# A change to a kernel

A Trainium2 kernel in raw Bass. Each change is traced through the code before it is run; then its result is given, and at the end why.

## The inputs

From the reference program:

~~~python
D_MODEL = 1024
BATCH = 1
SEQ = 128
DEPTH = 1
DEC_BATCH = 1
DEC_SEQ = 512
PAST_LEN = 256
GRID_W = 64
H_Q = 8
H_KV = 2
HD = 128
ROPE_F = HD // 4
ROPE_THETA = 10000.0
Q_BLOCK = 128
D_INNER = 2 * D_MODEL
SSD_P = 64
H_SSD = D_INNER // SSD_P
SSD_G = 8
SSD_N = 128
CONV_K = 5
CHUNK = 128
D_FF = 4 * D_MODEL
ALPHA = (2.0 * DEPTH) ** 0.25
BETA = (8.0 * DEPTH) ** -0.25
EPS = 1e-6
Q_DIM = H_Q * HD
KV_DIM = H_KV * HD
BC_DIM = SSD_G * SSD_N
XBC_DIM = D_INNER + 2 * BC_DIM
DT_DIM = 2 * H_SSD
GATE_DIM = 2 * D_MODEL
IN_DIM = Q_DIM + 2 * KV_DIM + D_INNER + XBC_DIM + DT_DIM + GATE_DIM
SPLIT_IDX = [Q_DIM, Q_DIM + KV_DIM, Q_DIM + 2 * KV_DIM, Q_DIM + 2 * KV_DIM + D_INNER,
             Q_DIM + 2 * KV_DIM + D_INNER + XBC_DIM, Q_DIM + 2 * KV_DIM + D_INNER + XBC_DIM + DT_DIM]
kernel_name = "hybrid_gqa_ssd_diffusion_prefix_step"
~~~

The reference program's inputs, by name, type and shape:

~~~text
x_prompt: float32 [1, 128, 1024]
x_sample: float32 [1, 512, 1024]
cache_k: float32 [1, 1, 256, 2, 128]
cache_v: float32 [1, 1, 256, 2, 128]
state_ssd: float32 [1, 1, 2, 32, 64, 128]
c: float32 [1, 1024]
c_ctx: float32 [1024]
w_mod: float32 [1, 1024, 6144]
b_mod: float32 [1, 6144]
w_in: float32 [1, 1024, 9792]
q_norm: float32 [1, 128]
k_norm: float32 [1, 128]
conv_w: float32 [1, 5, 4096]
conv_b: float32 [1, 4096]
a_log: float32 [1, 2, 32]
dt_bias: float32 [1, 2, 32]
d_skip: float32 [1, 32]
ssd_norm: float32 [1, 2048]
w_attn_o: float32 [1, 1024, 1024]
w_ssd_o: float32 [1, 2048, 1024]
w_out: float32 [1, 1024, 1024]
ln1_g: float32 [1, 1024]
ln1_b: float32 [1, 1024]
w_mlp1: float32 [1, 1024, 4096]
b_mlp1: float32 [1, 4096]
w_mlp2: float32 [1, 4096, 1024]
b_mlp2: float32 [1, 1024]
ln2_g: float32 [1, 1024]
ln2_b: float32 [1, 1024]
~~~

## The kernel

This version passes the check below. Parts that the changes do not touch are left out, as marked.

~~~python
import math
from contextlib import ExitStack, contextmanager
import concourse.bass as bass
from concourse import mybir
F32 = mybir.dt.float32
F32R = mybir.dt.float32r
ACT = mybir.ActivationFunctionType
ALU = mybir.AluOpType
AX = mybir.AxisListType
P = 128
D = 1024
KT = D // P
CTX, LAT, PAST = 128, 512, 256
NT = (CTX + LAT) // P
HQ, HKV, HD = 8, 2, 128
DI = 2 * D
NH, SP_ = 32, 64
NG, NS = 8, 128
R = NH // NG
# ... lines 20 to 26 left out
C_Z = HQ * HD + 2 * HKV * HD
C_XBC = C_Z + DI
C_DT = C_XBC + XBC
C_G = C_DT + 2 * NH
TP = CTX + 2 + LAT + 2
HALF = TP // 2
NCONV = CTX + 2 + LAT
BW = 256
GC = 32
K_ID, K_LE, K_GE, K_GT, K_LT, K_ONE, K_COS, K_SIN = (P * n for n in (0, 1, 2, 3, 4, 5, 6, 10))
# ... lines 37 to 40 left out
def tok(t):
    return 0 if t == 0 else 2 + t * P
def count(sem, step=1, start=0):
    return {"sem": sem, "step": step, "base": start, "k": 0, "round": None, "per": 0}
def value(c, back=0):
    v = c["step"] * (c["base"] + c["k"] - back)
    assert v > 0, "a wait stands where there is something to wait for"
    return v if c["round"] is None else c["round"] * (c["per"] * c["step"]) + v
# ... lines 49 to 70 left out
def build(nc, a, outs):
# ... lines 72 to 86 left out
    with ExitStack() as ctx:
        def sb(n, shape, dt=F32):
            return ctx.enter_context(nc.sbuf_tensor(n, shape, dt))
        def sem(n):
            return ctx.enter_context(nc.semaphore(n))
        raw = sb("raw", [P, 2, KT, BW])
        whi = sb("whi", [P, 2, KT, BW], F32R)
        wlo = sb("wlo", [P, 2, KT, BW], F32R)
        hh = sb("hh", [P, KT, TP], F32R)
        hl = sb("hl", [P, KT, TP], F32R)
# ... lines 97 to 110 left out
        A0 = -(-nc.sbuf_base // 64) * 64
# ... lines 112 to 114 left out
        ident = cst[:, K_ID:K_ID + P]
# ... lines 116 to 130 left out
        xin = c0(NT, D)
# ... lines 132 to 145 left out
        c2 = Carve(c1.at)
# ... lines 147 to 149 left out
        nrow = c2(2, HD)
        ms = c2(NT, 2)
        kout = c2(HKV * HD)
        wdt = c2(KT, 2 * NH)
# ... lines 154 to 168 stand in the diff
        hF = c5(NH, SP_)
# ... lines 170 to 178 left out
        ee = c5(2, 2, R, P)
        cbm = c5(2, NG, P)
        tq = c5(8, SP_)
        assert c5.at <= AR - 11 * 1024
        c5.at = AR - 11 * 1024
# ... lines 184 to 200 left out
        c4.at = c5x - DI
        pT = c4(2, (LAT + PAST) // P, LAT)
        assert c4.at <= AR - 11 * 1024
        c4.at = AR - 11 * 1024
# ... lines 205 to 207 left out
        c4.at = AR - 6400
# ... lines 209 to 216 left out
        c6.at = 2 * YW
# ... lines 218 to 226 left out
        xo = c8(NT, D)
# ... lines 228 to 233 left out
        c7.at = 4 * KT * BW
# ... lines 235 to 242 left out
        acc = ctx.enter_context(nc.psum_tensor("acc", [P, 4, 512], F32))
        tp = ctx.enter_context(nc.psum_tensor("tp", [P, 4, 512], F32))
        pair_of = lambda n: (acc if n % 4 < 2 else tp)[:, 2 * (n % 2):2 * (n % 2) + 2]
        turned_at = lambda t, k: (tp[:, 2 * (t % 2) + k // 4] if t < NT - 1 else acc[:, 1 + 2 * (k // 4)])[:, (k % 4) * P:(k % 4 + 1) * P]
# ... lines 247 to 253 stand in the diff
            acst_ok acs_out kcr_in kct_out rot_ok
# ... lines 255 to 267 left out
        W = lambda ap: ap.rearrange("(k p) n -> p k n", p=P)
        w_mod, w_in = W(a["w_mod"][0]), W(a["w_in"][0])
# ... lines 270 to 286 left out
        N_ZP, N_GP = DI // BW * NT, 2 * (2 * D // P)
        F_CTX, F_CTX_G, F_H0, F_BACK = 4, [2, 2, 2, 2, 2, 2, 1, 1], 6, 1
        F_LAT = [3, 3, 3, 3]
        F_LAT_G = [1, 0, 1, 0, 1, 1, 0, 1]
# ... lines 291 to 310 left out
        def _(sp):
            sp.dma_start(cst[:, 0:K_COS], a["consts"][:, 0:K_COS]).then_inc(s["rows_in"], 16)
            cw = a["conv_w"][0].rearrange("t (c p) -> (t c) p", p=P)
            rows = lambda ap: ap.rearrange("o (c p) -> (o c) p", p=P)
            sp.dma_start(prow[:, 0], cw[0:P]).then_inc(s["rows_in"], 16)
            sp.dma_start(prow[0:32, 1], cw[P:160]).then_inc(s["rows_in"], 16)
            sp.dma_start(prow[32:64, 1], rows(a["conv_b"])).then_inc(s["rows_in"], 16)
            sp.dma_start(prow[64:80, 1], rows(a["ssd_norm"])).then_inc(s["rows_in"], 16)
            sp.dma_start(prow[80:112, 1], rows(a["b_mlp1"])).then_inc(s["rows_in"], 16)
            sp.dma_start(prow[0:48, 2], rows(a["b_mod"])).then_inc(s["rows_in"], 16)
            sp.dma_start(prow[0:8, 3], a["c_ctx"].rearrange("(c p) -> c p", p=P)).then_inc(s["rows_in"], 16)
            sp.dma_start(prow[8:16, 3], rows(a["c"])).then_inc(s["rows_in"], 16)
            raws, mraws = pair("raw_in"), pair("mraw_in")
            lo, mod_used = count(s["lo_done"]), count(s["mod_used"])
            step(mod_used, KT)
            def load(slot, src):
# ... lines 327 to 339 stand in the diff
            for b in range(2):
                sp.dma_start(mraw[:, b], w_mod[:, :, (8 + b) * BW:(9 + b) * BW]).then_inc(mraws[b]["sem"], step(mraws[b]))
                step(mod_used)
            sp.dma_start(wdt, w_in[:, :, C_DT:C_DT + 2 * NH]).then_inc(s["dt_in"], 16)
            sp.dma_start(dtb, a["dt_bias"].rearrange("o a h -> o (a h)")[0].partition_broadcast(P)).then_inc(s["dt_in"], 16)
            sp.dma_start(alg, a["a_log"].rearrange("o a h -> o (a h)")[0].partition_broadcast(P)).then_inc(s["dt_in"], 16)
# ... lines 346 to 350 left out
                        sp.wait_ge(lo["sem"], value(lo, 2))
# ... lines 352 to 354 left out
                    sp.wait_ge(mod_used["sem"], value(mod_used, 2))
                    sp.dma_start(mraw[:, b], w_mod[:, :, bass.ds(i * (2 * BW) + (10 + b) * BW, BW)]).then_inc(mraws[b]["sem"], step(mraws[b]))
# ... lines 357 to 361 left out
                            sp.wait_ge(lo["sem"], value(lo, 2))
                        load(b, src[:, :, bass.ds(i * (2 * BW) + (col + b * BW), BW)])
            def block(src, col, b):
                step(lo)
                sp.wait_ge(lo["sem"], value(lo, 2))
                load(b % 2, src[:, :, col + b * BW:col + (b + 1) * BW])
            for b in range(2):
                block(w_in, C_Q, b)
            sp.dma_start(nrow[:, 0], a["q_norm"][0].partition_broadcast(P)).then_inc(s["norm_in"], 16)
            sp.dma_start(nrow[:, 1], a["k_norm"][0].partition_broadcast(P)).then_inc(s["norm_in"], 16)
            for b in range(2, 4):
                block(w_in, C_Q, b)
            sp.wait_ge(s["dt_act"], 1)
            hk = lambda ap: ap[0, 0].rearrange("(t p) h d -> p t (h d)", p=P)
            sp.dma_start(kcr, hk(a["cache_k"])).then_inc(s["kcr_in"], 16)
            for c in pair("nat_out"):
                step(c, 2 * (RX + RB))
                sp.wait_ge(c["sem"], value(c))
            for c in pair("conv_out"):
                step(c, 2 * 2 * (RB + RC))
                sp.wait_ge(c["sem"], value(c))
# ... lines 383 to 387 left out
                sp.dma_start(flat(bnx[b]), bn_d[c]).then_inc(bnin[b]["sem"], step(bnin[b]))
                sp.dma_start(flat(xs[b]), xs_d[c]).then_inc(xsin[b]["sem"], step(xsin[b]))
            def b_in(c):
                sp.dma_start(btx, bct_d[c][:, 0:NG]).then_inc(s["bt_in"], 16)
            def c_in(c, b):
                sp.dma_start(ctx_t[b], bct_d[c][:, NG:]).then_inc(ctin[b]["sem"], step(ctin[b]))
# ... lines 394 to 405 left out
            def weights(n):
                for p in range(pieces["k"], pieces["k"] + n):
                    b = block_done(p)
                    if b is None:
                        continue
                    if b + 4 < DI // BW:
                        block(w_in, C_Z, b + 4)
                    elif b + 4 < DI // BW + 2 * D // BW:
                        block(w_in, C_G, b + 4 - DI // BW)
                    elif b + 4 < DI // BW + 2 * D // BW + 4:
                        block(w_ao, 0, b + 4 - DI // BW - 2 * D // BW)
                step(pieces, n)
# ... lines 418 to 447 left out
                        sp.wait_ge(z["sem"], value(z))
# ... lines 449 to 474 left out
                sp.wait_ge(c["sem"], value(c))
# ... lines 476 to 494 left out
                sp.wait_ge(c["sem"], value(c))
            gat_in = pair("gat_in")
            def gate_in(k):
                sp.dma_start(gat[:, k % 2], g_d[k]).then_inc(gat_in[k % 2]["sem"], step(gat_in[k % 2]))
# ... lines 499 to 512 left out
                    sp.wait_ge(lo["sem"], value(lo, 2))
# ... lines 514 to 521 left out
                sp.wait_ge(c["sem"], value(c))
# ... lines 523 to 530 left out
                        sp.wait_ge(lo["sem"], value(lo, 2))
# ... lines 532 to 543 left out
                    sp.wait_ge(lo["sem"], value(lo, 2))
# ... lines 545 to 549 left out
                        sp.wait_ge(lo["sem"], value(lo, 2))
# ... lines 551 to 554 left out
                        sp.wait_ge(lo["sem"], value(lo, 2))
# ... lines 556 to 559 left out
                        sp.wait_ge(lo["sem"], value(lo, 2))
# ... lines 561 to 567 left out
                    sp.wait_ge(lo["sem"], value(lo, 2))
# ... lines 569 to 572 left out
                    sp.wait_ge(lo["sem"], value(lo, 2))
                load(b % 2, w_2[:, 3 * KT:4 * KT, b * BW:(b + 1) * BW])
            sp.wait_ge(lo["sem"], value(lo, 1))
# ... lines 576 to 590 left out
                po.wait_ge(turned["sem"], due(turned))
                po.dma_start(dst, nst[:, u]).then_inc(nat_out[u]["sem"], step(nat_out[u]))
            def store_conv(u, g):
                po.wait_ge(silu["sem"], due(silu))
                to = bct_d[:, :, g]
                po.dma_start(to[0], cvs[:, u, 0:P]).then_inc(conv_out[u]["sem"], step(conv_out[u]))
                po.dma_start(to[1:NT].rearrange("c p o t -> p c (o t)"),
                                                cvs[:, u, 2 + P:NCONV].rearrange("p (c t) -> p c t", t=P)).then_inc(conv_out[u]["sem"], step(conv_out[u]))
# ... lines 599 to 615 left out
                    po.wait_ge(copied["sem"], due(copied))
                    po.dma_start(qkt_d[h], qts[:, h % 2]).then_inc(qo[h % 2]["sem"], step(qo[h % 2]))
# ... lines 618 to 627 left out
            po.wait_ge(free["sem"], value(free))
# ... lines 629 to 647 left out
                            po.wait_ge(free["sem"], value(free))
                            po.dma_start(z_d.rearrange("t p c -> p t c")[:, part, b * BW:(b + 1) * BW],
                                         zst[:, part]).then_inc(z["sem"], step(z))
# ... lines 651 to 653 left out
                        po.wait_ge(free["sem"], value(free))
                        po.dma_start(g_d[u], gst[:, u % 2]).then_inc(go[u % 2]["sem"], step(go[u % 2]))
# ... lines 656 to 683 left out
                po.wait_ge(free["sem"], due(free))
                po.dma_start(m1_d[n], ast[:, n % 2]).then_inc(ao[n % 2]["sem"], step(ao[n % 2]))
            for c in ao:
                po.wait_ge(c["sem"], value(c))
# ... lines 688 to 696 left out
        def _(pe):
            lo, ready, free = count(s["lo_done"]), count(s["acc_ready"]), count(s["acc_free"])
            mod_used = count(s["mod_used"])
            turned, tfree, silu = count(s["turned"]), count(s["turned_free"]), count(s["conv_silu"])
            mcopied = count(s["mod_copied"])
            def mul(out, l, r, first=True, last=True):
                return pe.matmul(out, l, r, start=first, stop=last)
# ... lines 704 to 714 left out
            def mod_rows(n):
                r = MOD_ORDER[n]
                pe.wait_ge(s[f"mod_in{r}"], 16)
                mod_groups(mod0[:, r], acc[:, r % 4, r // 4 * BW:(r // 4 + 1) * BW]).then_inc(mod_used["sem"], step(mod_used))
            def mod_turn(p):
                pe.wait_ge(s["mod_rows"], p + 1)
                for m in range(2):
                    for b in range(2):
                        last = mul(modp(p)[:, m, b], mrow0(p)[:, (2 * m + b) * P:(2 * m + b + 1) * P], pick[:])
                last.then_inc(s["mod_cols"], 1)
            def turn_x(p):
                if p == 0:
                    pe.wait_ge(s["xn_ok"], NT)
                for k in (2 * p, 2 * p + 1):
                    if p:
                        pe.wait_ge(s[f"x_free{k % 2}"], p)
                    late, early = x_bank(k)
                    for t in range(NT):
                        last = pe.transpose(late[:, (t - 1) * P:t * P] if t else early, xin[:, t, k * P:(k + 1) * P], ident)
# ... lines 734 to 745 stand in the diff
                        pe.wait_ge(rows, k + 1)
                    for w, m in ((whi, mh), (whi, ml), (wlo, mh)):
                        for half in range(2):
# ... lines 749 to 752 left out
            def t_unit(slot, sub, u, mh, ml, rows=None):
                step(free)
                if some(free, 2):
                    pe.wait_ge(free["sem"], value(free, 2))
                t_pass(slot, sub, u, mh, ml, rows=rows).then_inc(ready["sem"], step(ready))
# ... lines 758 to 762 left out
                        pe.wait_ge(free["sem"], value(free, 2))
# ... lines 764 to 767 left out
                    last.then_inc(ready["sem"], step(ready))
            def turn_tile(n):
                pe.wait_ge(silu["sem"], due(silu))
                step(tfree)
                if some(tfree, 1):
                    pe.wait_ge(tfree["sem"], value(tfree, 1))
# ... lines 774 to 776 left out
                last.then_inc(turned["sem"], step(turned))
            def mod_turned():
                pe.wait_ge(mrows["sem"], due(mrows))
                step(mcopied)
                pe.wait_ge(mcopied["sem"], value(mcopied, 1))
                out = tp[:, 3, 0:8].rearrange("p (b c) -> p b c", c=2)
                for j in range(4):
                    last = mul(out[:, j], mrow[:, j * P:(j + 1) * P], pick[:])
                last.then_inc(mcols["sem"], step(mcols))
            def xbc_round(turning, begun=True, kept=True):
                for n in range(4):
                    if n % 2 == 0:
                        pe.wait_ge(lo["sem"], due(lo))
# ... lines 790 to 796 left out
                for b in range(2):
                    pe.wait_ge(mraws[b]["sem"], due(mraws[b]))
                    mod_groups(mraw[:, b], tp[:, 2, b * BW:(b + 1) * BW]).then_inc(mod_used["sem"], step(mod_used))
# ... lines 800 to 806 left out
                xbc_round(True)
# ... lines 808 to 823 stand in the diff
                    for b in range(2):
                        pe.wait_ge(lo["sem"], due(lo))
                        n_block(b, mh, ml)
            def qkv_block(n):
                pe.wait_ge(lo["sem"], due(lo))
                n_block(n % 2, hh, hl)
            turned, tfree = count(s["qk_turned"]), count(s["qk_copied"])
            def turn_heads(n):
# ... lines 832 to 834 left out
                    pe.wait_ge(tfree["sem"], value(tfree, 2))
                for h in range(2):
                    for t in range(NT):
                        dst = tp[:, 2 * h + 1, 0:P] if t == 0 else tp[:, 2 * h, (t - 1) * P:t * P]
                        last = pe.transpose(dst, rot[:, n % 2, t, h * HD:(h + 1) * HD], ident)
                    last.then_inc(turned["sem"], step(turned))
# ... lines 841 to 847 stand in the diff
            for j, (f, b) in enumerate(((K_LE, K_GE), (K_GT, K_LT), (K_ONE, K_ONE))):
                o = tp[:, 1 + j, 0:NT * 2 * NH].rearrange("p (t h) -> p t h", t=NT)
                mul(o[:, :, 0:NH], mask(f), dta[:, :, 0:NH])
# ... lines 851 to 857 left out
            pe.wait_ge(s["dt_dve"], 4)
# ... lines 859 to 867 left out
            pe.wait_ge(tfree["sem"], value(tfree))
# ... lines 869 to 877 left out
            last.then_inc(turned["sem"], step(turned))
            step(tfree)
            pieces = count(s["acc_ready"])
            def z_tile(p):
                slot, t, u = p // NT % 2, p % NT, p % 2
                if t == 0:
                    pe.wait_ge(lo["sem"], due(lo))
                step(free)
                pe.wait_ge(free["sem"], value(free, 2))
# ... lines 887 to 890 left out
                last.then_inc(ready["sem"], step(ready))
            def gate_piece(n):
                unit, half = n // 2, n % 2
                slot, sub = unit // 2 % 2, unit % 2
                if n % 4 == 0:
                    pe.wait_ge(lo["sem"], due(lo))
                step(free)
                pe.wait_ge(free["sem"], value(free, 2))
# ... lines 899 to 903 left out
                last.then_inc(ready["sem"], step(ready))
            def fill(n):
                for p in range(pieces["k"], pieces["k"] + n):
                    if p < N_ZP:
                        z_tile(p)
                    else:
                        gate_piece(p - N_ZP)
                step(pieces, n)
# ... lines 912 to 916 left out
                pe.wait_ge(btin["sem"], due(btin))
                pe.wait_ge(ctin[b]["sem"], due(ctin[b]))
                if some(qok):
                    pe.wait_ge(qok["sem"], value(qok))
                for g in range(NG):
                    last = mul(tp[:, g // 4, (g % 4) * P:(g % 4 + 1) * P], btx[:, g], ctx_t[b][:, g])
                last.then_inc(cbr["sem"], step(cbr))
# ... lines 924 to 926 left out
                        pe.wait_ge(hbin[q // 2]["sem"], due(hbin[q // 2]))
                    step(car)
                    if some(car, 1):
                        pe.wait_ge(car["sem"], value(car, 1))
                else:
                    if some(stc):
                        pe.wait_ge(stc["sem"], value(stc))
# ... lines 934 to 948 left out
                last.then_inc(quad["sem"], step(quad))
# ... lines 950 to 954 left out
                        pe.wait_ge(xd["sem"], due(xd))
                    states(q, b, sbk, c)
                pe.wait_ge(m_ok["sem"], due(m_ok))
# ... lines 958 to 960 left out
                        pe.wait_ge(qok["sem"], value(qok, 2))
# ... lines 962 to 964 left out
                last.then_inc(grp["sem"], step(grp))
# ... lines 966 to 969 left out
            pe.wait_ge(tfree["sem"], value(tfree))
            products(0)
            pe.wait_ge(bnin[0]["sem"], due(bnin[0]))
# ... lines 973 to 979 stand in the diff
            h0t, h0c = count(s["h0_turned"]), count(s["h0_ok"])
            def turn_h0(d):
                for j in range(4):
# ... lines 983 to 985 left out
                    for n in range(4):
                        c = 4 * j + n
# ... lines 988 to 994 stand in the diff
                    turn_h0(0)
                for q in range(4):
                    fill(F_BACK)
# ... lines 998 to 1003 left out
                    for k in range(2):
                        last = mul(acc[:, 2 + q % 2, k * R * SP_:(k + 1) * R * SP_], bnx[j % 2][:, 2 * q + k],
# ... lines 1006 to 1017 stand in the diff
                    scan_group(g, b, c)
            fill(F_END)
# ... lines 1020 to 1101 left out
            half = count(s["w_half"])
# ... lines 1103 to 1165 left out
            def mlp_products(out, t, wh, wl, ks, waits=False):
                for k in ks:
                    if waits:
                        pe.wait_ge(ff["sem"], due(ff))
                    for m, w in ((fh, wh), (fh, wl), (fl, wh)):
                        last = mul(out, m[:, k, tok(t):tok(t) + P], w[:, k], k == 0 and w is wh and m is fh, k == KT - 1 and m is fl)
                return last
            def first_two(outs, backs):
                pe.wait_ge(lo["sem"], due(lo))
                for t in range(2):
                    step(free)
                    pe.wait_ge(free["sem"], value(free, backs[t]))
                    mlp_products(outs[t], t, whi[:, 0], wlo[:, 0], range(KT - 1), t == 0)
# ... lines 1179 to 1192 stand in the diff
                seen = 1
                first_two([acc[:, 0, 0:BW], acc[:, 1, 0:BW]], (2, 3))
                for i in range(2, 4 * NT):
# ... lines 1196 to 1201 left out
                    mlp_products(acc[:, i % 4, 0:BW], t, *blocks[b], range(KT)).then_inc(ready["sem"], step(ready))
# ... lines 1203 to 1230 left out
        def _(act):
# ... lines 1232 to 1235 left out
            def split_hi(slot):
                act.wait_ge(raws[slot]["sem"], due(raws[slot]))
                act.activation(whi[:, slot], raw[:, slot], ACT.Copy).then_inc(hi["sem"], step(hi))
# ... lines 1239 to 1249 left out
            mod_used = count(s["mod_used"])
# ... lines 1251 to 1254 left out
            def modulated(p):
                k = 2 * p
                act.wait_ge(s["mod_copied"], p + 1)
                act.wait_ge(s["x_turned"], k + 1)
                if p:
                    act.wait_ge(s["h_ok"], k - 1)
# ... lines 1261 to 1263 left out
                last.then_inc(s["x_free0"], 1)
                act.wait_ge(s["x_free0"], p + 1)
                act.activation(hh[:, k], hf[:, 0], ACT.Copy).then_inc(s["hi_of_h"], 1)
                act.wait_ge(s["x_free1"], p + 1)
                act.activation(hh[:, k + 1], hf[:, 1], ACT.Copy).then_inc(s["hi_of_h"], 1)
# ... lines 1269 to 1271 left out
            rows_out(1)
# ... lines 1273 to 1281 stand in the diff
            turned, tfree = count(s["turned"]), count(s["turned_free"])
# ... lines 1283 to 1320 left out
            act.wait_ge(s["h_ok"], KT)
            every = [(ready, 4), (free, 4), (hi, 2), (raws[0], 1), (raws[1], 1), (conv, 4), (padded, 4), (silu, 4),
                     (mod_used, 2), (mrows, 1)]
# ... lines 1324 to 1329 stand in the diff
                xbc_round(True, True)
            xbc_round(False, True)
# ... lines 1332 to 1342 stand in the diff
            def heads_out(n):
                for h in range(2):
# ... lines 1345 to 1348 left out
                    act.activation(qts[:, h, 0:LAT], tp[:, 2 * h], ACT.Copy).then_inc(qc["sem"], step(qc))
# ... lines 1350 to 1389 left out
            def weights(n):
                for p in range(pieces["k"], pieces["k"] + n):
                    b = block_done(p)
                    if p < N_ZP:
                        z = zo[p % NT // 3]
                        if p % NT in (0, 3):
                            step(z)
                            act.wait_ge(z["sem"], value(z, 1))
                        act.wait_ge(ready["sem"], due(ready))
                        act.activation(zst[:, p % NT], acc[:, p % 2, 0:BW], ACT.Tanh, scale=0.5).then_inc(s["zt_ok"], 1)
                    else:
                        u, half = (p - N_ZP) // 2, p % 2
                        if half == 0:
                            if u == 0:
                                for z in zo:
                                    act.wait_ge(z["sem"], value(z))
                            step(go[u % 2])
                            act.wait_ge(go[u % 2]["sem"], value(go[u % 2], 1))
                        out_of_acc(gst[:, u % 2, half * HALF:(half + 1) * HALF], acc[:, half, 0:HALF], ACT.Copy)
                    if b is not None:
                        split_hi(b % 2)
                step(pieces, n)
# ... lines 1412 to 1414 left out
            def exps(n):
                b, c, g = n % 2, n // NG, n % NG
                act.wait_ge(s[f"abc_in{b}"], 16 * (n // 2 + 1))
                if n >= 2:
                    act.wait_ge(s["group_ready"], n - 1)
                for d in range(2):
                    for r in range(R):
                        h = d * NH + R * g + r
                        last = act.activation(ee[:, b, d, r], abc[:, b, d, r], ACT.Relu, bias=dta[:, c, h:h + 1], scale=-1.0)
                last.then_inc(falls["sem"], step(falls))
                act.wait_ge(falls["sem"], value(falls))
                if n + 2 < NT * NG:
                    decays_in(n + 2)
                act.activation(ee[:, b], ee[:, b], ACT.Exp, bias=kmx[:, c:c + 1], scale=-1.0).then_inc(e_ok["sem"], step(e_ok))
# ... lines 1429 to 1447 left out
            for g in range(NG):
                weights(F_CTX_G[g])
                if g % 2 == 1:
# ... lines 1451 to 1457 stand in the diff
                    act.wait_ge(h0t["sem"], due(h0t))
# ... lines 1459 to 1465 stand in the diff
                    h0_out(hF)
# ... lines 1467 to 1478 stand in the diff
                for g in range(NG):
                    weights(F_LAT_G[g])
                    if g + 2 < NG:
# ... lines 1482 to 1490 left out
            def exps(n):
                u = n % 2
                act.wait_ge(mx["sem"], due(mx))
                if n >= 2:
                    act.wait_ge(s["p_turned"], n - 1)
                if n < N_SCORE:
                    sc = acc[:, 2 * u:2 * u + 2].rearrange("p a b -> p (a b)")[:, 0:LAT + PAST]
                    act.activation(pr[:, u], sc, ACT.Exp, bias=sm[:, u, 0:1], scale=SCALE,
                                             accum_out=sm[:, u, 4:5]).then_inc(ex["sem"], step(ex))
                else:
                    for r in range(R):
                        last = act.activation(pr[:, u, r * P:(r + 1) * P], acc[:, 2 * u, r * P:(r + 1) * P], ACT.Exp,
                                              bias=sm[:, u, r:r + 1], scale=SCALE, accum_out=sm[:, u, 4 + r:5 + r])
                    last.then_inc(ex["sem"], step(ex))
# ... lines 1505 to 1568 left out
            half, msum, mhi = count(s["w_half"]), count(s["merge_sum"]), count(s["merge_hi"])
# ... lines 1570 to 1651 left out
        def _(dve):
# ... lines 1653 to 1655 left out
            def do(ins):
                ins.then_inc(dv["sem"], step(dv))
                dve.wait_ge(dv["sem"], value(dv))
            def split_lo(slot):
                dve.wait_ge(hi["sem"], due(hi))
                dve.tensor_tensor(wlo[:, slot], raw[:, slot], whi[:, slot].bitcast(F32), ALU.subtract).then_inc(lo["sem"], step(lo))
# ... lines 1662 to 1680 left out
            def deviations():
                dve.tensor_scalar(mv[:, :, 2], mv[:, :, 1], EPS, None, ALU.add).then_inc(var["sem"], step(var))
# ... lines 1683 to 1687 left out
            def weighed(t, x, rows):
                do(dve.scalar_tensor_tensor(x, x, mv[:, t, 0:1], rows[:, 0], ALU.subtract, ALU.mult))
# ... lines 1690 to 1697 stand in the diff
                normed(t, xin[:, t], xin[:, t]).then_inc(s["xn_ok"], 1)
            def lower_h(k):
                dve.wait_ge(s["hi_of_h"], k + 1)
                dve.tensor_tensor(hl[:, k], hf[:, k % 2], hh[:, k].bitcast(F32), ALU.subtract).then_inc(s["h_ok"], 1)
            def modulated(p):
# ... lines 1703 to 1710 left out
                dve.wait_ge(s["x_turned"], k + 2)
# ... lines 1712 to 1714 left out
                last.then_inc(s["x_free1"], 1)
            modulated(0)
            lower_h(0)
            lower_h(1)
# ... lines 1719 to 1728 stand in the diff
            split_lo(1)
# ... lines 1730 to 1748 left out
            def mod_columns(i):
# ... lines 1750 to 1753 left out
                dve.tensor_tensor(dst, parts, over(bias, 4, 2), ALU.add).then_inc(cmod["sem"], step(cmod))
            def smoothed(n, ct):
                convolve(n, ct)
                if n % 2 == 1:
# ... lines 1758 to 1763 stand in the diff
                    smoothed(n, i * 4 + (4 + n))
                    if n == 0:
                        mod_columns(i)
# ... lines 1767 to 1775 stand in the diff
            msf = ms.rearrange("p t h -> p (t h)")
            def squared(n):
# ... lines 1778 to 1781 left out
                dve.tensor_scalar(msf, msf, 1.0 / HD, EPS, ALU.mult, ALU.add).then_inc(var["sem"], step(var))
# ... lines 1783 to 1840 left out
                dve.wait_ge(c["sem"], value(c))
# ... lines 1842 to 1848 stand in the diff
                        dve.wait_ge(s["zt_ok"], p + 1)
# ... lines 1850 to 1856 stand in the diff
            car, sqi = count(s["carried_ok"]), count(s["sq_in"])
# ... lines 1858 to 1872 left out
            def masked():
                dve.wait_ge(cbr["sem"], due(cbr))
                tpv = tp[:, 0:2].rearrange("p a (g t) -> p (a g) t", t=P)
                dve.tensor_tensor(cbm[:, 0], tpv, le8, ALU.mult)
                dve.tensor_tensor(cbm[:, 1], tpv, ge8, ALU.mult).then_inc(cbo["sem"], step(cbo))
                dve.wait_ge(cbo["sem"], value(cbo))
# ... lines 1879 to 1887 stand in the diff
                h = slice(8 * q, 8 * q + 8)
# ... lines 1889 to 1895 left out
                if c < NT - 1:
# ... lines 1897 to 1899 left out
                    dve.tensor_tensor(hF[:, h], hF[:, h], v(banks(q)[1]), ALU.add).then_inc(car["sem"], step(car))
# ... lines 1901 to 1914 left out
            def gated(c, q):
                if c:
                    dve.wait_ge(zqin[q % 2]["sem"], due(zqin[q % 2]))
                    z = zq[:, q % 2]
                else:
                    if q == 0:
                        dve.wait_ge(s["yc_in"], 32)
                    z = z0[:, q * 512:(q + 1) * 512]
                y = flat(y_of(c))[:, q * 512:(q + 1) * 512]
                dve.tensor_tensor(y, y, z, ALU.mult).then_inc(sqi["sem"], step(sqi))
# ... lines 1925 to 1944 left out
            for j, c in ((1, 4), (2, 3), (3, 2)):
# ... lines 1946 to 1956 left out
                for q in range(4):
# ... lines 1958 to 1964 left out
                    weights(F_BACK)
                dve.wait_ge(bok["sem"], value(bok))
            for c in range(1, NT):
# ... lines 1968 to 1978 stand in the diff
                            scaled(c, b, q + 1)
# ... lines 1980 to 1989 stand in the diff
                u = n % 2
# ... lines 1991 to 2009 left out
            def att_lower(h):
                dve.wait_ge(ahi["sem"], due(ahi))
                if h < HQ:
                    cols = (slice(h, h + 1), slice(CTX + 2, NCONV))
                    src = tp[:, 2 + h % 2].unsqueeze(1)
                else:
                    cols = (slice(R * (h - HQ), R * (h - HQ) + R), slice(0, CTX))
# ... lines 2017 to 2105 left out
            def gated_out(n):
                for i in range(units["k"], units["k"] + n):
                    t, b = OUT[i]
                    cols = slice(b * BW, (b + 1) * BW)
# ... lines 2110 to 2133 left out
            def lower(t):
                dve.wait_ge(s["h2_hi"], t + 1)
                cols = slice(tok(t), tok(t) + P)
                dve.tensor_tensor(hl[:, :, cols], hft[:, t % 2], hh[:, :, cols].bitcast(F32), ALU.subtract).then_inc(s["h2_ok"], 1)
            def lower_last():
                t, h = NT - 1, slice(KT // 2, KT)
                cols = slice(tok(t), tok(t) + P)
# ... lines 2141 to 2185 left out
            def relu_round(i):
                for n in range(KT):
# ... lines 2188 to 2190 left out
                    dve.tensor_scalar(both(r), pair_of(n)[:, :, 0:HALF], b1, 0.0, ALU.add, ALU.max).then_inc(free["sem"], step(free))
# ... lines 2192 to 2195 left out
                    dve.tensor_tensor(fl[:, n], sqb, fh[:, n].bitcast(F32), ALU.subtract).then_inc(ff["sem"], step(ff))
                    if n % 2 == 1:
                        split_lo(n // 2 % 2)
            def second_round():
                for b in range(4):
# ... lines 2201 to 2207 stand in the diff
                relu_round(i)
                second_round()
            relu_round(3)
            def last_unit(i):
                t, b = LAST[i]
                cols = slice(b * BW, (b + 1) * BW)
                dve.wait_ge(ready["sem"], due(ready))
                dve.tensor_tensor(xo[:, t, cols], xo[:, t, cols], acc[:, i % 4, 0:BW], ALU.add).then_inc(free["sem"], step(free))
# ... lines 2216 to 2218 left out
                dve.bn_stats(st6[:, t, b], xo[:, t, cols]).then_inc(dv["sem"], step(dv))
# ... lines 2220 to 2244 left out
def kernel(**inputs):
# ... lines 2246 to 2263 left out
    outs = [nc.dram_tensor(f"out_{n}", shape, F32, kind="ExternalOutput").ap() for n, shape in enumerate(_OUTS)]
# ... lines 2265 to 2267 left out
~~~

## The check

Each version is built for the chip and then run in the instruction-level simulator with its race detector on. The run must end, and the outputs must be finite and agree with the reference within bounds. A version can fail by a data race, a semaphore race, a deadlock, NaN or inf, wrong values, a read of memory that it has not written, or a refusal by the build. The simulator fills memory that was never written with NaN and refuses most reads of bytes that still belong to an earlier tile.

## Change 1, to the kernel above

~~~diff
--- before.py
+++ after.py
@@ -154,15 +154,16 @@
         dtb = c2(2 * NH)
         alg = c2(2 * NH)
         dtu = c2(3, NT, 2 * NH)
+        fold = c2(2 * NH)
         mrow = t5.rearrange("p t n -> p (t n)")[:, 0:2 * BW]
         c2.at = -(-c2.at // 8) * 8
         assert c0.at <= AR - KT * GC and c2.at + 4 * KT * NH <= AR - KT * GC
-        wdh = nc.alloc_sbuf_tensor_at("dt_hi", [P, KT, 2 * NH], F32R, offset=A0 + 4 * c2.at)
-        wdl = nc.alloc_sbuf_tensor_at("dt_lo", [P, KT, 2 * NH], F32R, offset=A0 + 4 * (c2.at + 2 * KT * NH))
+        wdc = nc.alloc_sbuf_tensor_at("dt_parts", [P, KT, 4 * NH], F32R, offset=A0 + 4 * c2.at)
+        wdh, wdl = wdc[:, :, 0:2 * NH], wdc[:, :, 2 * NH:]
         c2.at += 4 * KT * NH
         kcr = c2(PAST // P, HKV * HD)
         kct = c2(HKV * PAST)
-        dtt = c2(TP)[0:2 * NH]
+        dtt = c2(TP)
         acst = c2(NT * P)[0:2 * NH]
         grow = c2(2, P)[0:2 * KT]
         c5 = Carve()
@@ -247,7 +248,7 @@
         modp = lambda p: acc[:, p, 0:8].rearrange("p (m b c) -> p m b c", m=2, c=2)
         MOD_ORDER = (0, 4, 1, 5, 2, 6, 3, 7)
         x_bank = lambda k: (tp[:, 2 * (k % 2)], tp[:, 2 * (k % 2) + 1, 0:P])
-        names = """rows_in rows_turned x_in xn_ok x_turned x_free0 x_free1 hi_of_h h_ok modc_ok mod_used
+        names = """rows_in rows_turned x_in x_in1 x_in3 xn_ok x_turned x_free0 x_free1 hi_of_h h_ok modc_ok mod_used
             mod_rows mod_cols cond_ok pick_ok raw_in0 raw_in1 mraw_in0 mraw_in1 hi_done lo_done w_half
             acc_ready acc_free dve_step act_step conv_ok conv_silu turned turned_free nat_out0 nat_out1
             conv_out0 conv_out1 dt_in dt_dve dt_act dt_pe
@@ -327,13 +328,16 @@
                 sp.dma_start(raw[:, slot], src).then_inc(raws[slot]["sem"], step(raws[slot]))
             sp.dma_start(mod0[:, 0], w_mod[:, :, 0:BW]).then_inc(s["mod_in0"], 16)
             sp.dma_start(xin[:, 0], a["x_prompt"][0]).then_inc(s["x_in"], 16)
-            sp.dma_start(xin[:, 1:NT], a["x_sample"][0].rearrange("(t p) d -> p t d", p=P)).then_inc(s["x_in"], 16)
+            xs_tiles = a["x_sample"][0].rearrange("(t p) d -> p t d", p=P)
+            sp.dma_start(xin[:, 1:3], xs_tiles[:, 0:2]).then_inc(s["x_in1"], 16)
+            sp.dma_start(xin[:, 3:NT], xs_tiles[:, 2:4]).then_inc(s["x_in3"], 16)
             def mod_in(*rs):
                 for r in rs:
                     sp.dma_start(mod0[:, r], w_mod[:, :, r * BW:(r + 1) * BW]).then_inc(s[f"mod_in{r}"], 16)
-            mod_in(*MOD_ORDER[1:])
-            for b in range(2):
-                load(b, w_in[:, :, C_XBC + b * BW:C_XBC + (b + 1) * BW])
+            mod_in(*MOD_ORDER[1:6])
+            load(0, w_in[:, :, C_XBC:C_XBC + BW])
+            mod_in(*MOD_ORDER[6:])
+            load(1, w_in[:, :, C_XBC + BW:C_XBC + 2 * BW])
             step(lo, 2)
             sp.dma_start(cst[:, K_COS:], a["consts"][:, K_COS:]).then_inc(s["norm_in"], 16)
             sp.wait_ge(s["h_ok"], KT)
@@ -734,12 +738,18 @@
                     last.then_inc(s["x_turned"], 1)
             for n in range(4):
                 mod_rows(n)
-            for p in range(KT // 2):
-                if p > 1:
-                    mod_rows(2 * p)
-                    mod_rows(2 * p + 1)
-                turn_x(p)
-                mod_turn(p)
+            turn_x(0)
+            mod_turn(0)
+            mod_rows(4)
+            turn_x(1)
+            mod_turn(1)
+            mod_rows(5)
+            mod_rows(6)
+            turn_x(2)
+            mod_turn(2)
+            mod_rows(7)
+            turn_x(3)
+            mod_turn(3)
             def t_pass(slot, sub, u, mh, ml, k0=0, first=True, end=True, rows=None):
                 for k in range(KT):
                     if rows is not None:
@@ -808,16 +818,15 @@
             xbc_round(False)
             with rounds(pe, RC - 1, *every):
                 xbc_round(False, kept=False)
-            mod_turned()
             pe.wait_ge(s["dt_dve"], 1)
-            pe.wait_ge(mcopied["sem"], value(mcopied))
             pe.wait_ge(tfree["sem"], value(tfree))
             for k in range(KT):
-                for w, m in ((wdh, hh), (wdh, hl), (wdl, hh)):
+                for m in (hh, hl):
                     for half in range(2):
-                        last = mul(tp[0:2 * NH, half, 0:HALF], w[:, k], m[:, k, half * HALF:(half + 1) * HALF],
-                                   k == 0 and w is wdh and m is hh, k == KT - 1 and w is wdl)
+                        last = mul(tp[:, half, 0:HALF], wdc[:, k], m[:, k, half * HALF:(half + 1) * HALF],
+                                   k == 0 and m is hh, k == KT - 1 and m is hl)
             last.then_inc(s["dt_pe"], 1)
+            mod_turned()
             n_each = [(lo, 2), (ready, 2 * NT), (free, 2 * NT)]
             def n_stream(n, mh, ml):
                 with rounds(pe, n, *n_each):
@@ -841,7 +850,7 @@
             qkv_block(0)
             pe.wait_ge(s["dt_act"], 2)
             for t in range(NT):
-                last = pe.transpose(tp[:, 2, t * 2 * NH:(t + 1) * 2 * NH], dtt[:, tok(t):tok(t) + P], ident[0:2 * NH, 0:2 * NH])
+                last = mul(tp[:, 2, t * 2 * NH:(t + 1) * 2 * NH], dtt[:, tok(t):tok(t) + P], fold)
             last.then_inc(s["dt_pe"], 1)
             qkv_block(1)
             pe.wait_ge(s["dt_dve"], 3)
@@ -973,7 +982,7 @@
             for g in range(NG):
                 fill(F_CTX_G[g])
                 scan_group(g, 0, 0)
-            fill(2)
+            fill(F_H0 - 1)
             pe.wait_ge(s["h0_in"], 32)
             pe.wait_ge(qok["sem"], value(qok))
             pe.wait_ge(stc["sem"], value(stc))
@@ -988,7 +997,7 @@
                         last = pe.transpose(tp[:, j % 2, n * P:(n + 1) * P], h0raw[d][:, c * P:(c + 1) * P], ident)
                     last.then_inc(h0t["sem"], step(h0t))
             turn_h0(1)
-            fill(F_H0 - 2)
+            fill(1)
             bst, bfree, xwo = count(s["back_ready"]), count(s["back_ok"]), count(s["xwb_ok"])
             for j in range(1, 4):
                 if j == 2:
@@ -1006,12 +1015,13 @@
                                    xwb[:, q % 2, k * R:(k + 1) * R])
                     last.then_inc(bst["sem"], step(bst))
             for c in range(1, NT):
-                fill(F_LAT[c - 1])
+                fill(1)
                 if c == 1:
                     pe.wait_ge(bfree["sem"], value(bfree))
                     pe.wait_ge(h0c["sem"], value(h0c))
                 b = (c + 1) % 2
                 products(b)
+                fill(F_LAT[c - 1] - 1)
                 pe.wait_ge(bnin[b]["sem"], due(bnin[b]))
                 for g in range(NG):
                     fill(F_LAT_G[g])
@@ -1179,14 +1189,14 @@
                 for t in range(2):
                     mlp_products(outs[t], t, whi[:, 0], wlo[:, 0], [KT - 1], t == 0).then_inc(ready["sem"], step(ready))
             def second_products():
-                first_two([acc[:, 0, 0:BW], acc[:, 2, 0:BW]], (2, 2))
+                first_two([acc[:, 0, 0:BW], acc[:, 1, 0:BW]], (4, 4))
                 for b in range(4):
                     if b:
                         pe.wait_ge(lo["sem"], due(lo))
                     for t in range(2 if b == 0 else 0, NT):
                         step(free)
-                        pe.wait_ge(free["sem"], value(free, 2))
-                        mlp_products(acc[:, 2 * ((NT * b + t) % 2), 0:BW], t, whi[:, b % 2], wlo[:, b % 2],
+                        pe.wait_ge(free["sem"], value(free, 4))
+                        mlp_products(acc[:, (NT * b + t) % 4, 0:BW], t, whi[:, b % 2], wlo[:, b % 2],
                                      range(KT)).then_inc(ready["sem"], step(ready))
             def last_products():
                 blocks = [(whi[:, 0], wlo[:, 0]), (whi[:, 1], wlo[:, 1]), (w3h[:, 0], w3l[:, 0]), (w3h[:, 1], w3l[:, 1])]
@@ -1273,9 +1283,9 @@
             modulated(0)
             modulated(1)
             rows_out(2)
+            split_hi(0)
             modulated(2)
             rows_out(3)
-            split_hi(0)
             modulated(3)
             split_hi(1)
             conv, silu = count(s["conv_ok"]), count(s["conv_silu"])
@@ -1324,6 +1334,8 @@
             turning = [(turned, 4), (tfree, 4), (nat_out[0], 2), (nat_out[1], 2)]
             storing = [(conv_out[0], 4), (conv_out[1], 4)]
             xbc_round(True, False, False, False)
+            act.wait_ge(s["dt_in"], 48)
+            act.activation(wdh, wdt, ACT.Copy).then_inc(s["dt_act"], 1)
             with rounds(act, RX - 1, *every, *turning):
                 xbc_round(True, False)
             with rounds(act, RB, *every, *turning, *storing):
@@ -1332,11 +1344,9 @@
             with rounds(act, RC - 1, *every, *storing):
                 xbc_round(False, True, False)
             mod_row()
-            act.wait_ge(s["dt_in"], 48)
-            act.activation(wdh[:], wdt, ACT.Copy).then_inc(s["dt_act"], 1)
             act.activation(alg, alg, ACT.Exp).then_inc(steps["sem"], step(steps))
             act.wait_ge(s["dt_pe"], 1)
-            act.activation(dtt.rearrange("p (a b) -> p a b", a=2), tp[0:2 * NH, 0:2, 0:HALF], ACT.Copy).then_inc(s["dt_act"], 1)
+            act.activation(dtt.rearrange("p (a b) -> p a b", a=2), tp[:, 0:2, 0:HALF], ACT.Copy).then_inc(s["dt_act"], 1)
             qt, qc, qo = count(s["qk_turned"]), count(s["qk_copied"]), pair("qts_out")
             def block_tile(n, t, dst):
                 out_of_acc(dst[:, t], acc[:, 2 * ((NT * n + t) % 2), 0:BW], ACT.Copy)
@@ -1451,7 +1461,7 @@
                     states_out(g // 2)
                 if g + 2 < NG:
                     exps(g + 2)
-            weights(2)
+            weights(F_H0 - 1)
             h0t, h0c = count(s["h0_turned"]), count(s["h0_ok"])
             def h0_out(buf):
                 for j in range(4):
@@ -1459,7 +1469,7 @@
                     act.activation(flat(buf)[:, j * 512:(j + 1) * 512], tp[:, j % 2], ACT.Copy).then_inc(h0c["sem"], step(h0c))
             act.wait_ge(s["yr_out0"], 16)
             h0_out(backs[0])
-            weights(F_H0 - 2)
+            weights(1)
             for j in range(1, 4):
                 if j == 2:
                     act.wait_ge(s["st_out"], 32)
@@ -1467,12 +1477,12 @@
                 for q in range(4):
                     weights(F_BACK)
             for c in range(1, NT):
+                exps(NG * c)
                 weights(1)
-                exps(NG * c)
                 if c > 1:
                     squares(c - 1, 2, zq[:, 0])
+                exps(NG * c + 1)
                 weights(1)
-                exps(NG * c + 1)
                 if c > 1:
                     squares(c - 1, 3, zq[:, 1])
                 weights(F_LAT[c - 1] - 2)
@@ -1690,8 +1700,9 @@
                 return dve.scalar_tensor_tensor(x, x, mv[:, t, 2:3], rows[:, 1], ALU.mult, ALU.add)
             def normed(t, dst, src):
                 return dve.tensor_scalar(dst, src, mv[:, t, 2:3], mv[:, t, 3:4], ALU.mult, ALU.add)
-            dve.wait_ge(s["x_in"], 32)
-            for t in range(NT):
+            for t, landed in ((0, "x_in"), (1, "x_in1"), (2, None), (3, "x_in3"), (4, None)):
+                if landed:
+                    dve.wait_ge(s[landed], 16)
                 statistics(t, xin[:, t])
             deviations()
             for t in range(NT):
@@ -1719,10 +1730,10 @@
             modulated(1)
             lower_h(2)
             lower_h(3)
+            split_lo(0)
             modulated(2)
             lower_h(4)
             lower_h(5)
-            split_lo(0)
             modulated(3)
             lower_h(6)
             lower_h(7)
@@ -1758,6 +1769,10 @@
                     split_lo(n // 2)
             for n in range(4):
                 smoothed(n, n)
+            dve.tensor_tensor(fold, ident[:, 0:2 * NH], ident[:, 2 * NH:], ALU.add)
+            dve.wait_ge(s["dt_in"], 48)
+            dve.wait_ge(s["dt_act"], 1)
+            dve.tensor_tensor(wdl, wdt, wdh.bitcast(F32), ALU.subtract).then_inc(s["dt_dve"], 1)
             with rounds(dve, RX + RB + RC - 1, (free, 4), (conv, 4), (hi, 2), (lo, 2), (dv, 16), (cmod, 1),
                         (mcols, 1)) as i:
                 for n in range(4):
@@ -1767,9 +1782,6 @@
             mod_columns(RX + RB + RC - 1)
             dve.wait_ge(cmod["sem"], value(cmod))
             dve.tensor_scalar(modc[:, 4 * KT:5 * KT], modc[:, 4 * KT:5 * KT], 1.0, None, ALU.add).then_inc(s["modc_ok"], 1)
-            dve.wait_ge(s["dt_in"], 48)
-            dve.wait_ge(s["dt_act"], 1)
-            dve.tensor_tensor(wdl[:], wdt, wdh[:].bitcast(F32), ALU.subtract).then_inc(s["dt_dve"], 1)
             mid = lambda ap: ap.unsqueeze(1).broadcast_to([P, NT, 2 * NH])
             hd = lambda ap: ap.rearrange("p t (h d) -> p t h d", d=HD)
             heads = lambda ap: ap.rearrange("p t (h d) -> p (t h) d", d=HD)
@@ -1842,7 +1854,13 @@
             dve.wait_ge(s["out_kv"], 48)
             dve.wait_ge(s["dsk_in"], 16)
             pieces = count(s["acc_ready"])
+            owed = {"slot": None}
+            def lower_owed():
+                if owed["slot"] is not None:
+                    split_lo(owed["slot"])
+                owed["slot"] = None
             def weights(n):
+                lower_owed()
                 for p in range(pieces["k"], pieces["k"] + n):
                     b = block_done(p)
                     if p < N_ZP:
@@ -1850,7 +1868,8 @@
                         dve.scalar_tensor_tensor(zst[:, p % NT], zst[:, p % NT], 1.0, acc[:, p % 2, 0:BW],
                                                  ALU.add, ALU.mult).then_inc(free["sem"], 1)
                     if b is not None:
-                        split_lo(b % 2)
+                        lower_owed()
+                        owed["slot"] = b % 2
                 step(pieces, n)
             xin_, (cbr, cbo, e_ok, m_ok) = pair("xs_in"), (count(s[n]) for n in ("cb_ready", "cb_ok", "e_ok", "m_ok"))
             xd, grp_q, quad, qok = (count(s[n]) for n in ("xd_ok", "group_ready", "states_ready", "quad_ok"))
@@ -1879,9 +1898,7 @@
             def weighted(g):
                 b = e_ok["k"] % 2
                 dve.wait_ge(e_ok["sem"], due(e_ok))
-                for d in range(2):
-                    last = dve.tensor_tensor(ee[:, b, d], ee[:, b, d], cbm[:, d, g].unsqueeze(1).broadcast_to([P, R, P]), ALU.mult)
-                do(last)
+                do(dve.tensor_tensor(ee[:, b], ee[:, b], cbm[:, :, g].unsqueeze(2).broadcast_to([P, 2, R, P]), ALU.mult))
                 dve.tensor_tensor(ee[:, b, 0], ee[:, b, 0], ee[:, b, 1], ALU.add).then_inc(m_ok["sem"], step(m_ok))
             y_of = lambda c: yy if c % 2 == 0 else yz
             def carried(c, b, q):
@@ -1968,11 +1985,13 @@
                 b, y = (c + 1) % 2, y_of(c)
                 scaled(c, b, 0)
                 if c == 1:
-                    weights(F_LAT[c - 1])
+                    weights(1)
                 masked()
                 for g in range(NG):
                     weighted(g)
-                    weights(F_LAT_G[g] + (F_LAT[c - 1] if g == 0 and c > 1 else 0))
+                    if g in (4, 6):
+                        gated(c, g // 2 - 2)
+                    weights(F_LAT_G[g] + (F_LAT[c - 1] - (c == 1) if g == 0 else 0))
                     if g % 2 == 1:
                         q = g // 2
                         if g + 1 < NG:
@@ -1980,10 +1999,11 @@
                         carried(c, b, q)
                         if q:
                             combined(y, q - 1, y[:, 8 * q - 8:8 * q])
-                            gated(c, q - 1)
                 combined(y, 3, y[:, 24:32])
+                gated(c, 2)
                 gated(c, 3)
             weights(F_END)
+            lower_owed()
             score, mx, ex, prob = (count(s[n]) for n in ("score_ready", "max_ok", "exp_ok", "prob_ok"))
             ahi, aok = count(s["att_hi"]), count(s["att_ok"])
             def maxima(n):
@@ -2201,7 +2221,7 @@
                     cols = slice(b * BW, (b + 1) * BW)
                     for t in range(NT):
                         dve.wait_ge(ready["sem"], due(ready))
-                        dve.tensor_tensor(xo[:, t, cols], xo[:, t, cols], acc[:, 2 * ((NT * b + t) % 2), 0:BW],
+                        dve.tensor_tensor(xo[:, t, cols], xo[:, t, cols], acc[:, (NT * b + t) % 4, 0:BW],
                                           ALU.add).then_inc(free["sem"], step(free))
                     split_lo(b % 2)
             with rounds(dve, 3, (ready, KT + 4 * NT), (free, KT + 4 * NT), (hi, 8), (lo, 8), (relu, KT), (sq, KT), (ff, KT)) as i:
~~~

### Trace

**1. Hunks in order.**
- Arena: adds `fold`; joins `wdh`/`wdl` as `wdc` [P, 8, 128]; `dtt` takes all 128 partitions.
- Names: adds `x_in1`, `x_in3`.
- SP: splits the x load in two; moves the first `raw` load among the `mod0` loads.
- PE setup: reorders `mod_rows`.
- PE dt: two products per k into `tp` banks 0-1; `mod_turned` moves behind; the `mcopied` wait goes; a `fold` product replaces the transpose.
- PE scan: `fill` splits move around `turn_h0` and `products`.
- PE MLP: `second_products` rotates over acc banks 0-3.
- ACT: `split_hi(0)` and the `wdh` copy move earlier; `weights`/`exps` are reordered.
- DVE: per-tile x waits; `split_lo(0)` and `wdl` move earlier and `fold` is added; `owed` defers `split_lo`; one-instruction multiply in `weighted`; `gated` moves; banks `% 4`.

**2. x load.** Each new semaphore gets one DMA of 16. DVE waits 16 before tiles 0, 1 and 3; tile 2 shares tile 1's DMA and tile 4 shares tile 3's. Every read is covered, and `xn_ok` passes that order to PE.

**3. Modulation order.** `MOD_ORDER` puts rows 0,1 in acc bank 0, rows 2,3 in bank 1, rows 4,5 in bank 2 and rows 6,7 in bank 3. `mod_turn(2)` needs `mod_rows` 3, whose copy needs rows 4 and 5; PE issues row 5 before `turn_x(2)`. `mod_turn(3)` needs row 7, issued before `turn_x(3)`. No cycle arises. Row 6 writes bank 3 while ACT may read bank 2: different banks.

**4. Early split.** ACT: `rows_out(2)`, `split_hi(0)`, `modulated(2)`. DVE: `lower_h(3)`, `split_lo(0)`, `modulated(2)`. ACT's `h_ok` wait for p = 2 is 3, met by `lower_h(2)`. `raw` slot 0 is loaded with no earlier consumer.

**5. dt values.** Output partitions 0-63 hold wdh·(hh+hl), and 64-127 hold wdl·(hh+hl). `fold` is 1 at p = h and p = h+64, so `mul(..., dtt[:, tok(t):tok(t) + P], fold)` transposes and sums both. HALF = 322 fits one bank. All 128 partitions of `dtt` are written. The extra hl·wdl term only improves the sum. `fold` precedes the `dt_dve` increment on DVE, and PE reads it after `dt_act` 2, which follows `dt_pe` 1 and `dt_dve` 1.

**6. dt waits.** ACT waits `dt_in` 48 after its first round. SP issues those three DMAs before its loop, and ACT has passed `h_ok` KT. DVE then waits `dt_act` 1 after four units; ACT's first round needs nothing DVE does later, as far as printed.

**7. Removed `mcopied` wait.** The dt products write `tp` banks 0 and 1, guarded by `tfree`. Bank 2, read by ACT's `mod_row`, is next written behind `dt_act` 2, later on ACT. Bank 3 is next written by the mask products behind `dt_dve` 3, after DVE's last `mod_columns`. Those waits close it.

**8. Who else uses `dt_act` 1?** SP: `sp.wait_ge(s["dt_act"], 1)` before the `kcr` load. It used to imply that `mod_row` and all conv rounds were finished on ACT; now it implies only round 0. The remaining guard is SP's wait for query block 3: `lo` of block 1, which DVE splits at n = 3 of the last conv round. PE's last `mod_groups` comes after that unit and is not ordered by it. Does `kcr` cover bytes read there? The assert keeps c2 through `wdl` below `AR - KT * GC`, but does not bound `kcr`. What sits in that tail, and where `kcr` ends, stand in omitted lines. The weakened wait is a real risk, but no overlap is shown.

**9. Space.** `fold` adds 64 floats, 256 bytes; `wdc` equals the two old tensors. The total cannot be formed.

**10. Fills.** Pieces before c = 1: 4 + 14 + 6 + 12 = 36. PE does piece 36, then products, then 37, 38, and 39 at g = 0. Piece 38 needs `free` of 36, given by DVE's `weights(1)` before `masked`. DVE then takes 3 - 1 + 1 = 3 pieces: 37, 38, 39. ACT takes 36, 37, 38, then 39. Counts agree. Around h0, 5 + 1 = 6 on PE and ACT; DVE's call is left out.

**11. `owed`.** For most z blocks, PE's wait `value(free, 2)` needs DVE to have made pieces of a later `weights` call, which flushes first. For gates, piece 43 falls at c = 1, g = 7; its split is flushed at c = 2, g = 0. The weights it prepares are needed at piece 48, c = 2, g = 2, so PE is safe. Piece 47 is owed at g = 0 and flushed at g = 1, ahead of piece 52. The end calls `lower_owed()`.

**12. SP under `owed`.** `block` waits `value(lo, 2)`, which is the deferred split. After piece 43 DVE runs `gated(1, 2)`, `gated(1, 3)` and `masked` before the flush, all needing SP's loads. If SP issued those behind its weight wait, a cycle would result. SP's loop order is left out; nothing printed shows that cycle.

**13. `gated` and `weighted`.** `combined` 0 runs at g = 3 and `gated` 0 at g = 4; `combined` 1 at g = 5 and `gated` 1 at g = 6; 2 and 3 follow their sums. The `sq_in` order is unchanged. `weighted` reads `cbm` with free dims 2, R (step 0), P: three dims, within the three-dimensional tensor-tensor patterns the Trainium skill gives in "DVE: scalar operands, raw-bit mode, write accounting and state across instructions". The multiply still closes with `do`.

**14. `exps` order.** `exps(16)` waits `group_ready` 15 and `exps(17)` waits 16, all from chunk 1; PE finishes those without chunk 2's pieces.

**15. Second products.** Count after relu is 8. i = 0 waits 5, so pair 4 (banks 0-1) is free; i = 1 waits 6; i = 2 waits 7 and i = 3 waits 8, both beyond pair 5 (banks 2-3). i = 4 waits 9, unit 0's release of bank 0. i = 19 uses bank 3 and waits for unit 15. DVE reads the same `% 4`, and 20 units are a multiple of 4. The next round's pair 0 now needs unit 17, where formerly it needed unit 18; pair 1 still needs unit 19. Neither needs a stronger wait than before.

**16. Weighing.** No certain fault appears. Two risks rest on omitted lines: the `kcr` load behind an earlier `dt_act` 1 (a race), and SP behind deferred splits (a deadlock). The riskiest new access with printed lines is PE's read of `fold` and `dtt`, closed by `pe.wait_ge(s["dt_act"], 2)`. The forecast is a pass, with moderate doubt.

Verdict before the run: it passes the check (chance of passing: 62 in 100).

### Result

The version failed with a data race.

~~~text
RaceCondition: Single-core race (core 0)
WRITE(arena_49) without proper synchronization with prior op READ(arena_49) which is PE instruction #1929, but this WRITE is only synchronized with PE instructions through #1920. The current op is SDMA packets on HWDGE queue of SP (qSPDynamicHW) engines 0,1,2,3,4,5,6,7,8,9,10,11,12,13,14,15 (#65 on engine 0).
Prior Instruction I-2021 :  PE Matmult wait:S[mraw_in1]>=128 out=[dt.float32@tp_set+1280:[[2048, 32], [1, 256]]] in=[dt.float32@arena_49_set+2048:[[26584, 128], [1, 256]], dt.float32@arena_49_set+26328:[[26584, 128], [1, 32]]] start_tensor_calc=True stop_tensor_calc=False tile_size=(128, 32) tile_position=(0, 0) 
Current Instruction I-150 :  SP DMACopy out=[dt.float32@arena_49_set+24536:[[26584, 128], [1, 2048]]] in=[dt.float32@xs_nat_set:[[2048, 128], [1, 2048]]] queue=qSPDynamicHW mode=Copy oob_is_err=True cce_op=AluOpType.bypass single_packet=False ant_dge_precooked=True  update:S[xs_in0]+=16
~~~

## Trying a fix

Step 8 found the weakened `dt_act` 1. PE #1929 (I-2021), the `mod_groups` of `mraw[:, 1]`, reads the 32 floats at 26328; SP's `xs_in0` load fills 24536-26583, ordered only through PE #1920. `dt_act` 2 follows `dt_pe` 1, after every `mod_groups`, and also guards `kcr`.

~~~diff
--- before.py
+++ after.py
@@ -376,5 +376,5 @@
             for b in range(2, 4):
                 block(w_in, C_Q, b)
-            sp.wait_ge(s["dt_act"], 1)
+            sp.wait_ge(s["dt_act"], 2)
             hk = lambda ap: ap[0, 0].rearrange("(t p) h d -> p t (h d)", p=P)
             sp.dma_start(kcr, hk(a["cache_k"])).then_inc(s["kcr_in"], 16)
~~~

`dt_act` 2 comes from ACT's copy into `dtt`, behind `mod_row` and `dt_pe` 1, so SP's later loads follow PE's last read of the tail. The dt products need neither `kcr` nor any load behind this wait, and query blocks 0 to 3 are issued before it, so no cycle should arise. The deferred splits of step 12, and other accesses after the stopping point, remain untested risks, likely small. Chance of passing: 77 in 100.

The patched version passed the check.

The pass confirms that waiting for `dt_act` 2 closes the reported race and brings no deadlock in the simulator; the patched version was not run on a chip. It is a cure: the early `wdh` copy stays, and SP's later loads follow PE's last `mod_groups`. It gives up the `kcr` load's freedom to run beside the dt products. Whether `kcr` itself needed the later wait rests on left-out lines.

## Why change 1 failed

The rule that decides the case, that engines run independently unless a semaphore orders them, is in the Trainium skill's "Trainium Architecture — The Big Picture". Before the change, ACT's increment stood behind `mod_row()`, so SP's unchanged wait for 1 also held back the loads that overwrite the tail. A chip could overwrite the operand early and spoil the modulation columns; not run.

The trace in hindsight. Step 8 reached the right line, `sp.wait_ge(s["dt_act"], 1)`, and rightly saw that the last `mod_groups` was no longer ordered before it. It then tested only `kcr` and stopped, although the wait stands ahead of later SP loads too, among them `sp.dma_start(flat(xs[b]), xs_d[c])`. The printed assert keeps `c0`, and `c2` through `wdl`, out of the top `KT * GC` columns, whereas `c5.at = AR - 11 * 1024` moves the carve for the scan into the top 11264 columns, where that tail lies. The lines that carve `xs` are left out, and it is the message that shows its load reaching the tail; following the loads past `kcr` would have raised the question.

Step 16 therefore ranked an unordered overwrite as a mere risk and forecast a pass. The `kcr` doubt is closed in the patched version by the wait for 2. The deadlock suspected behind deferred splits is absent there: the `owed` lines are unchanged and the version passes.

To carry over. When an increment is moved earlier, list every wait, on any engine, that counts that increment. For each one, check every later read or write that relied on what used to precede the increment, not only the next DMA.
